# A change to a kernel

A Trainium2 kernel in raw Bass. Each change is traced through the code before it is run; then its result is given, and at the end why.

## The inputs

From the reference program:

~~~python
D_MODEL = 1024
BATCH = 1
SEQ = 1024
DEPTH = 1
CHUNK = 64
HEAD_DIM = 64
NORM_EPS = 1e-6
SB_HEADS = 4
SB_BLOCK = 128
SWA_HEADS = 4
SWA_KV_HEADS = 2
SWA_GROUP = SWA_HEADS // SWA_KV_HEADS
SWA_WINDOW = 128
SWA_WINDOW_CHUNKS = SWA_WINDOW // CHUNK
GLA_HEADS = 4
GLA_DK = 64
GLA_DV = 128
GLA_GATE_RANK = 16
GLA_GATE_TAU = 16.0
SB_W = SB_HEADS * HEAD_DIM
SWA_QW = SWA_HEADS * HEAD_DIM
SWA_KVW = SWA_KV_HEADS * HEAD_DIM
GLA_KW = GLA_HEADS * GLA_DK
GLA_VW = GLA_HEADS * GLA_DV
MIX_W = SB_W + SWA_QW + GLA_VW
IN_SPLITS = (SB_W, SB_W, SB_W, SWA_QW, SWA_KVW, SWA_KVW, GLA_KW, GLA_KW, GLA_VW, GLA_VW, GLA_GATE_RANK)
IN_W = sum(IN_SPLITS)
PEER_HEADS = 8
PEER_KEYS = 128
PEER_EXPERTS = PEER_KEYS * PEER_KEYS
PEER_DQ = 256
PEER_TOPK = 16
PEER_TOKEN_BLOCK = 128
kernel_name = "hybrid_sb_swa_gla_peer_trunk"
F32 = jnp.float32
_drawn_inputs = setup_inputs
def setup_inputs(seed: int = 0) -> dict:
    key = jax.random.key(seed)
    ks = jax.random.split(key, 20)
    n = jax.random.normal
    L, D = DEPTH, D_MODEL
    return {
        "x": n(ks[0], (BATCH, SEQ, D), F32),
        "c": n(ks[1], (BATCH, D), F32),
        "w_ada": n(ks[2], (L, D, 6 * D), F32) * (0.3 * D ** -0.5),
        "b_ada": n(ks[3], (L, 6 * D), F32) * 0.01,
        "g_norm_mix": 1.0 + 0.02 * n(ks[4], (L, D), F32),
        "w_in": n(ks[5], (L, D, IN_W), F32) * D ** -0.5,
        "g_q": 1.0 + 0.02 * n(ks[6], (L, HEAD_DIM), F32),
        "g_k": 1.0 + 0.02 * n(ks[7], (L, HEAD_DIM), F32),
        "sinks": 0.5 * n(ks[8], (L, SWA_HEADS), F32),
        "w_gla_a": n(ks[9], (L, GLA_GATE_RANK, GLA_KW), F32) * GLA_GATE_RANK ** -0.5,
        "b_gla_a": 0.01 * n(ks[10], (L, GLA_KW), F32),
        "g_mix_out": 1.0 + 0.02 * n(ks[11], (L, MIX_W), F32),
        "w_out": n(ks[12], (L, MIX_W, D), F32) * MIX_W ** -0.5,
        "g_norm_ffn": 1.0 + 0.02 * n(ks[13], (L, D), F32),
        "w_peer_q": n(ks[14], (L, D, PEER_HEADS * PEER_DQ), F32) * D ** -0.5,
        "peer_keys": n(ks[15], (L, 2, PEER_KEYS, PEER_DQ // 2), F32) * (PEER_DQ // 2) ** -0.5,
        "peer_u": n(ks[16], (L, PEER_EXPERTS, D), F32) * D ** -0.5,
        "peer_v": n(ks[17], (L, PEER_EXPERTS, D), F32),
    }
def setup_inputs(seed=0):
    import zlib
    import numpy as np
    out = dict(_drawn_inputs(seed))
    spreads = {}
    factors = {'b_ada': 3.414,
     'g_norm_mix': 6.988,
     'g_q': 8.0,
     'g_k': 8.0,
     'sinks': 8.0,
     'w_gla_a': 3.623,
     'b_gla_a': 64.0,
     'g_mix_out': 21.594,
     'g_norm_ffn': 26.198}
    for name, (base, spread) in spreads.items():
        noise = np.random.default_rng([zlib.crc32(name.encode()), seed]).standard_normal(out[name].shape)
        drawn = base * np.exp(spread * noise) if base else spread * noise
        out[name] = __import__('jax').numpy.asarray(drawn.astype(out[name].dtype))
    for name, factor in factors.items():
        out[name] = (out[name] * factor).astype(out[name].dtype)
    return out
~~~

## The kernel

This version passes the check below. Parts that the changes do not touch are left out, as marked.

~~~python
from contextlib import ExitStack
import numpy as np
import concourse.bass as bass
from concourse import mybir
F32 = mybir.dt.float32
F32R = mybir.dt.float32r
U32 = mybir.dt.uint32
ALU = mybir.AluOpType
ACT = mybir.ActivationFunctionType
AX = mybir.AxisListType
P = 128
T = 1024
NT = T // P
D = 1024
KD = D // P
HALF = 512
EPS = 1e-6
HD = 64
H = 4
DV = 128
CHUNK = 64
RANK = 16
TAU = 16.0
PH = 8
KEYS = 128
TOPK = 16
NEG = -1.0e30
SOFT_LINEAR = 30.0
NFM = 8
TMW = 256
NTM = 7
TM_SBV, TM_SWQ, TM_SWK, TM_SWV, TM_GV, TM_GG = 0, 256, 512, 640, 768, 1280
QKG = 6
SWA_ORDER = (0, 2, 1, 3)
NA = 4
NB_TILES = NT - NA
TA = NA * P
TBD = NB_TILES * P
PICKS = P * NA
class Steps:
    def __init__(self, eng, sem):
        self.eng, self.sem, self.n = eng, sem, 0
# ... lines 43 to 56 left out
def allocators(nc, ctx):
    def sb(name, shape, dt=F32):
        return ctx.enter_context(nc.sbuf_tensor(name, shape, dt))
    def ps(name, shape, dt=F32):
        return ctx.enter_context(nc.psum_tensor(name, shape, dt))
    def sem(name):
        TAKEN.append(nc.alloc_semaphore(name))
        return TAKEN[-1]
    return sb, ps, sem
class Norm:
    def __init__(self, nc, ctx, k, src, which, hi, lo, tag):
        sb, ps, sem = allocators(nc, ctx)
        self.nc, self.k, self.src, self.which, self.hi, self.lo = nc, k, src, which, hi, lo
        self.x = sb(tag + "x", [P, 4, D])
        self.square = sb(tag + "square", [P, D])
        self.ssq = sb(tag + "ssq", [P, NT])
        self.std = sb(tag + "std", [P, NT])
        self.rstd = sb(tag + "rstd", [P, NT])
        self.eps = sb(tag + "eps", [P, 1])
        self.xn = sb(tag + "xn", [P, 2, D])
        self.full = sb(tag + "full", [P, 2, KD, P])
        self.turned = ps(tag + "turned", [P, 2, KD, P])
        self.x_in = [sem(tag + f"x_in{b}") for b in range(4)]
        (self.ssq_ready, self.std_ready, self.rstd_ready, self.normed, self.turned_ready, self.full_ready,
         self.hi_ready, self.lo_ready, self.eps_ready) = map(
            sem, [tag + n for n in ("ssq_ready", "std_ready", "rstd_ready", "normed", "turned_ready", "full_ready",
                                    "hi_ready", "lo_ready", "eps_ready")])
    def columns(self, parts, n):
        per = NT // len(parts)
        return parts[n // per][:, :, n % per * P:(n % per + 1) * P]
    def load(self, sp, n):
        if n >= 4:
            sp.wait_ge(self.normed, n - 3)
        sp.dma_start(self.x[:, n % 4], self.src[n * P:(n + 1) * P, :]).then_inc(self.x_in[n % 4], 16)
    def deviation(self, act, n):
        act.wait_ge(self.x_in[n % 4], 16 * (n // 4 + 1))
        if n == 0:
            act.wait_ge(self.eps_ready, 1)
        self.nc.scalar.activation(self.square[:], self.x[:, n % 4], ACT.Square,
                                  accum_out=self.ssq[:, n:n + 1]).then_inc(self.ssq_ready, 1)
        act.wait_ge(self.ssq_ready, n + 1)
        self.nc.scalar.activation(self.std[:, n:n + 1], self.ssq[:, n:n + 1], ACT.Sqrt, bias=self.eps[:, 0:1],
                                  scale=1.0 / D).then_inc(self.std_ready, 1)
    def split_high(self, act, n):
        act.wait_ge(self.full_ready, n + 1)
        self.nc.scalar.activation(self.columns(self.hi, n), self.full[:, n % 2], ACT.Copy).then_inc(self.hi_ready, 1)
    def prepare(self, dve):
        self.nc.vector.memset(self.eps[:], EPS).then_inc(self.eps_ready, 1)
    def normalise(self, dve, n):
        dve.wait_ge(self.std_ready, n + 1)
        dve.wait_ge(self.x_in[n % 4], 16 * (n // 4 + 1))
        self.nc.vector.reciprocal(self.rstd[:, n:n + 1], self.std[:, n:n + 1]).then_inc(self.rstd_ready, 1)
        dve.wait_ge(self.rstd_ready, n + 1)
        if n >= 2:
            dve.wait_ge(self.turned_ready, n - 1)
        self.nc.vector.tensor_scalar(self.xn[:, n % 2], self.x[:, n % 4], self.rstd[:, n:n + 1], None,
                                     ALU.mult).then_inc(self.normed, 1)
    def modulate(self, dve, n):
        dve.wait_ge(self.turned_ready, n + 1)
        if n >= 2:
            dve.wait_ge(self.lo_ready, n - 1)
        for j in range(KD):
            last = self.nc.vector.tensor_scalar(self.full[:, n % 2, j], self.turned[:, n % 2, j],
                                                self.k.scale[:, self.which, j:j + 1],
                                                self.k.shift[:, self.which, j:j + 1], ALU.mult, ALU.add)
        last.then_inc(self.full_ready, 1)
    def split_low(self, pool, n):
        pool.wait_ge(self.hi_ready, n + 1)
        self.nc.gpsimd.tensor_tensor(self.columns(self.lo, n), self.full[:, n % 2],
                                     self.columns(self.hi, n).bitcast(F32), ALU.subtract).then_inc(self.lo_ready, 1)
    def turn(self, pe, n):
        pe.wait_ge(self.normed, n + 1)
        if n >= 2:
            pe.wait_ge(self.full_ready, n - 1)
        for j in range(KD):
            mm = self.nc.tensor.transpose(self.turned[:, n % 2, j], self.xn[:, n % 2, j * P:(j + 1) * P],
                                          self.k.ident[:])
        mm.then_inc(self.turned_ready, 1)
    def on_scalar(self, act):
        self.deviation(act, 0)
        self.deviation(act, 1)
        for n in range(NT):
            if n + 2 < NT:
                self.deviation(act, n + 2)
            self.split_high(act, n)
    def on_vector(self, dve):
        self.normalise(dve, 0)
        self.normalise(dve, 1)
        for n in range(NT):
            self.modulate(dve, n)
            if n + 2 < NT:
                self.normalise(dve, n + 2)
# ... lines 149 to 177 stand in the diff
        norm = Norm(nc, ctx, k, d["x"], 0, (hi,), (lo,), "n1_")
        HJ = KD // 2
        BUF = 4
        c_raw = sb("c_raw", [P, KD])
        c_sig = sb("c_sig", [P, KD])
        c_act = k.c_act
        c_rep = sb("c_rep", [P, KD, P])
        b_col, g_col = k.b_col, k.g_col
        w = sb("w_ada_half", [P, BUF, KD, HALF])
        masked = sb("ada_masked", [P, HJ, P])
        column = sb("ada_column", [P, HJ])
        row = ps("mod_row", [P, BUF, HALF])
        w_in = [sem(f"ada_w_in{b}") for b in range(BUF)]
        const_in, c_in, small_in, c_sig_ready, c_ready, row_ready, row_taken, vec = map(sem, (
# ... lines 192 to 194 left out
        with nc.Block() as block:
            @block.sync
            def _(sp):
                def load_half(i):
                    m, h = halves[i]
                    src = d["w_ada"][:, m * D + h * HALF:m * D + (h + 1) * HALF].rearrange("(k p) n -> p k n", p=P)
                    sp.dma_start(w[:, i % BUF], src).then_inc(w_in[i % BUF], 16)
                sp.dma_start(c_raw[:], d["c_col"]).then_inc(c_in, 16)
                load_half(0)
                for dst, name in constants:
                    sp.dma_start(dst[:], d[name]).then_inc(const_in, 16)
                for dst, name in ((b_col, "b_ada_col"), (g_col, "g_norm_col")):
                    sp.dma_start(dst[:], d[name]).then_inc(small_in, 16)
                for which, dst in enumerate((k.gate1, k.gate2)):
                    sp.dma_start(dst[:], d["b_gate_rep"][:, which]).then_inc(small_in, 16)
# ... lines 210 to 216 left out
            def _(act):
                act.wait_ge(c_in, 16)
                nc.scalar.activation(c_sig[:], c_raw[:], ACT.Sigmoid).then_inc(c_sig_ready, 1)
                norm.on_scalar(act)
            @block.gpsimd
            def _(pool):
                norm.on_gpsimd(pool)
# ... lines 224 to 273 left out
def project_in(nc, k, d, hi, lo, fm, tm, lr_wide):
    with ExitStack() as ctx:
        sb, ps, sem = allocators(nc, ctx)
        raw = sb("w_in_raw", [P, 2, KD * TMW])
        whi = sb("w_in_hi", [P, 2, KD * TMW], F32R)
        wlo = sb("w_in_lo", [P, KD * TMW], F32R)
        out = ps("w_in_out", [P, 2, 2048])
        HJ = KD // 2
        BUFS = 4
# ... lines 283 to 292 left out
        hi_ready, lo_ready, done, evacuated = map(
            sem, ("w_in_hi_ready", "w_in_lo_ready", "w_in_done", "w_in_evacuated"))
# ... lines 295 to 313 left out
        with nc.Block() as block:
# ... lines 315 to 333 left out
            def _(act):
                for n, (kind, j, wide) in enumerate(jobs):
                    act.wait_ge(w_arrived[n % 2], 16 * (n // 2 + 1))
                    if n >= 2:
                        act.wait_ge(done, n - 1)
                    nc.scalar.activation(whi[:, n % 2, 0:KD * wide], raw[:, n % 2, 0:KD * wide],
                                         ACT.Copy).then_inc(hi_ready, 1)
                    if n >= 1:
                        evacuate(act, n - 1, 0)
                evacuate(act, len(jobs) - 1, 0)
# ... lines 344 to 389 left out
            def _(pe):
# ... lines 391 to 403 left out
                for n, (kind, j, wide) in enumerate(jobs):
# ... lines 405 to 411 left out
                    if kind == "tm":
                        for t in range(NT):
                            at = slice(t * P, (t + 1) * P)
                            low_weights_last = [(hi, wh), (lo, wh)] * KD + [(hi, wl)] * KD
                            for i, (a, b) in enumerate(low_weights_last):
                                if t == 0 and i == 2 * KD:
                                    pe.wait_ge(lo_ready, n + 1)
                                kk = i // 2 if i < 2 * KD else i - 2 * KD
                                mm = nc.tensor.matmul(out[:, n % 2, t * TMW:(t + 1) * TMW], a[:, kk, at], b[:, kk],
                                                      start=i == 0, stop=i == 3 * KD - 1)
                    else:
                        for s in range(2):
                            at = slice(s * HALF, (s + 1) * HALF)
                            for i, (a, b) in enumerate([(wh, hi), (wh, lo)] * KD + [(wl, hi)] * KD):
                                if s == 0 and i == 2 * KD:
                                    pe.wait_ge(lo_ready, n + 1)
                                kk = i // 2 if i < 2 * KD else i - 2 * KD
# ... lines 429 to 433 left out
def stick_breaking(nc, k, d, fm, tm, o, w_out):
    units = [(h, j) for h in range(H) for j in range(NT - 1, -1, -1)]
# ... lines 436 to 443 left out
    with ExitStack() as ctx:
        sb, ps, sem = allocators(nc, ctx)
# ... lines 446 to 449 left out
        square = sb("sb_square", [P, 2, D - H * HD])
        head_square = sb("sb_head_square", [P, NT, HD])
        ssq = sb("sb_ssq", [P, NT, 3 * H])
        std = sb("sb_std", [P, NT, 3 * H])
        rstd = sb("sb_rstd", [P, NT, 3 * H])
        eps = sb("sb_eps", [P, 1])
        z = ps("sb_z", [P, DEPTH, T])
        out = ps("sb_out", [P, 2, HALF])
        q_scaled, z_ready, capped, e_ready, l_ready, p_ready, run_ready, logw_ready, w_ready, pv_done, o_out, vec, \
            squared, summed, rooted, rstd_ready, head_summed, head_rooted, scaled, eps_ready = \
            map(sem, ("q_scaled", "z_ready", "capped", "e_ready", "l_ready", "p_ready", "run_ready", "logw_ready",
                      "w_ready", "pv_done", "o_out", "sb_vec", "sb_squared", "sb_summed", "sb_rooted", "sb_rstd_ready",
                      "sb_head_summed", "sb_head_rooted", "sb_scaled", "sb_eps_ready"))
# ... lines 463 to 469 stand in the diff
                    h, j = units[u]
                    rows = slice((h % 2) * HD, (h % 2 + 1) * HD)
                    if u >= DEPTH:
                        pe.wait_ge(w_ready, u - DEPTH + 1)
                    for a, b in banks(j):
                        mm = nc.tensor.matmul(z[:, u % DEPTH, a:b], fm[rows, 2 + h // 2, j * P:(j + 1) * P],
                                              fm[rows, h // 2, a:b], start=True, stop=False, skip_group_check=True)
                    mm.then_inc(z_ready, 1)
                def log_weights(u):
                    h, j = units[u]
                    pe.wait_ge(p_ready, u + 1)
                    for a, b in banks(j):
                        nc.tensor.matmul(z[:, u % DEPTH, a:b], k.neg_tri[:], sp_sb[:, u % 2, a:b], start=False,
# ... lines 483 to 511 left out
            def _(dve):
                s = Steps(dve, vec)
                nc.vector.memset(eps[:], EPS).then_inc(eps_ready, 1)
# ... lines 515 to 654 left out
        sb, ps, sem = allocators(nc, ctx)
        bias = sb("sw_bias", [P, H, W2])
# ... lines 657 to 666 left out
        raw = ps("sw_raw", [P, H, W2])
        turned = ps("sw_turned", [P, 2 * H, P])
# ... lines 669 to 681 left out
            def _(sp):
                sp.dma_start(bias[:], d["swa_bias"]).then_inc(sw_in, 16)
                sp.dma_start(sinks[:], d["sinks_rep"]).then_inc(sw_in, 16)
                sp.dma_start(k.mix_gain[:], d["g_mix_rep"]).then_inc(gain_in, 16)
            @block.gpsimd
            def _(pool):
                pool.wait_ge(gain_in, 16)
                pool.wait_ge(sig_ready, 1)
                for t in range(NT):
                    part = tm[:, t, TM_GG:TM_GG + H * DV]
                    nc.gpsimd.tensor_tensor(part, part, sig[:, t], ALU.mult).then_inc(silu_ready, 1)
                    pool.wait_ge(silu_ready, t + 1)
                    nc.gpsimd.tensor_tensor(part, part, k.mix_gain[:, D - H * DV:D], ALU.mult)
# ... lines 695 to 766 left out
                def turn(m):
                    pe.wait_ge(e_ready, m + 1)
                    if m >= 1:
                        pe.wait_ge(pt_ready, m)
                    for _, half in window(m):
                        for c in range(H):
                            mm = nc.tensor.transpose(turned[:, half * H + c], logit[:, m % 2, c, half * P:(half + 1) * P],
                                                     k.ident[:])
                    mm.then_inc(turned_ready, 1)
# ... lines 776 to 792 left out
def gated_linear(nc, k, d, fm, tm, lr, o):
    NC = T // CHUNK
    with ExitStack() as ctx:
        sb, ps, sem = allocators(nc, ctx)
# ... lines 797 to 812 left out
        ssq = sb("gl_ssq", [P, NT, QKG])
        rstd = sb("gl_rstd", [P, NT, QKG])
        eps = sb("gl_eps", [P, 1])
# ... lines 816 to 829 left out
        with nc.Block() as block:
            @block.sync
            def _(sp):
                for dst, name in ((wa, "w_gla_a"), (ba, "b_gla_col"), (fresh, "chunk_fresh"), (near, "gla_near"),
                                  (gains, "qk_gain_rep")):
                    sp.dma_start(dst[:], d[name]).then_inc(gl_in, 16)
# ... lines 836 to 897 left out
                def prepare(m):
                    update(2 * m)
                    if m < NT - 1:
                        update(2 * m + 1)
                    scores(m)
# ... lines 903 to 934 left out
            def _(dve):
# ... lines 936 to 944 left out
                for g in range(2):
                    dve.wait_ge(soft_ready, g + 1)
                    s.link(nc.vector.scalar_tensor_tensor(pre[:, g], soft[:, g], -1.0, pre[:, g], ALU.mult, ALU.min))
                    nc.vector.tensor_tensor_scan(cum[:, g], fresh[:], pre[:, g], 0.0, ALU.mult,
                                                 ALU.add).then_inc(cum_ready, 1)
                for g in range(2):
# ... lines 951 to 954 left out
                    ends = by_chunk[:, g, :, CHUNK - 1:CHUNK].to_broadcast([P, NC, CHUNK])
                    nc.vector.tensor_tensor(pre[:, g].rearrange("p (n c) -> p n c", c=CHUNK), ends, by_chunk[:, g],
                                            ALU.subtract).then_inc(diff_ready, 1)
                for t in range(NT):
                    dve.wait_ge(square_ready, t + 1)
                    nc.vector.tensor_reduce(ssq[:, t], square[:, t % 2], AX.X, ALU.add).then_inc(ssq_ready, 1)
# ... lines 961 to 963 left out
                def advance(n):
# ... lines 965 to 967 left out
                    for g in range(2):
                        for r in range(2):
                            rows = slice(r * HD, (r + 1) * HD)
                            new = upd[rows, n % 2, g, r * DV:(r + 1) * DV]
                            if n == 0:
                                last = nc.vector.tensor_copy(state[rows, 1, g], new)
                            else:
                                last = nc.vector.scalar_tensor_tensor(state[rows, n + 1, g], state[rows, n, g],
                                                                      decay[rows, g, n:n + 1], new, ALU.mult, ALU.add)
                    last.then_inc(state_ready, 1)
                for m in range(NT):
                    if m == 1:
                        dve.wait_ge(std_ready, 1)
                        nc.vector.reciprocal(rstd[:], ssq[:]).then_inc(rstd_ready, 1)
                    advance(2 * m)
                    if m < NT - 1:
                        advance(2 * m + 1)
                    dve.wait_ge(score_ready, m + 1)
                    if m >= 2:
# ... lines 987 to 1101 stand in the diff
AFTER_HEADS = 8
ROUTED = PH * PER_HEAD + AFTER_HEADS
assert ROUTED + STEPS * PER_STEP == KEYS
class Ahead:
    def __init__(self, nc, ctx, d, hi, lo, acts, tag, base):
        sb, ps, sem = allocators(nc, ctx)
        self.nc, self.src, self.hi, self.lo, self.acts, self.base = nc, d["peer_u"], hi, lo, acts, base
        self.u = sb(tag + "u", [P, 2, KD, P])
        self.uhi = sb(tag + "uhi", [P, 2, KD, P], F32R)
        self.ulo = sb(tag + "ulo", [P, 2, KD, P], F32R)
        self.out = sb(tag + "act", [P, 2, TA])
        self.ps = ps(tag + "dots", [P, 2, TA])
        self.u_in = [sem(tag + "u_in0"), sem(tag + "u_in1")]
        self.stored = [sem(tag + "stored0"), sem(tag + "stored1")]
        self.uhi_ready, self.ulo_ready, self.dots_ready, self.gelu_ready = (
            sem(tag + n) for n in ("uhi_ready", "ulo_ready", "dots_ready", "gelu_ready"))
    def load(self, sp, n, c):
        at = n + self.base
        src = self.src[at] if isinstance(n, int) else self.src[bass.ds(at, 1)].rearrange("a p k i -> (a p) k i")
        sp.dma_start(self.u[:, c], src).then_inc(self.u_in[c], 16)
# ... lines 1122 to 1124 left out
    def load_and_store(self, sp, n, c, more):
# ... lines 1126 to 1129 left out
        at = n + self.base
        dst = self.acts[at] if isinstance(n, int) else self.acts[bass.ds(at, 1)].rearrange("a i t -> (a i) t")
        sp.dma_start(dst, self.out[:, c]).then_inc(self.stored[c], 16)
    def stores_done(self, sp, count):
        for c in range(2):
            sp.wait_ge(self.stored[c], 16 * count // 2)
    def split_high(self, act, n, c, turn, first):
        act.wait_ge(self.u_in[c], 16 * turn + 16)
        if not first:
            act.wait_ge(self.dots_ready, n - 1)
        self.nc.scalar.activation(self.uhi[:, c], self.u[:, c], ACT.Copy).then_inc(self.uhi_ready, 1)
    def split_low(self, eng, n, c, first):
        eng.wait_ge(self.uhi_ready, n + 1)
        if not first:
            eng.wait_ge(self.dots_ready, n - 1)
        eng.tensor_tensor(self.ulo[:, c], self.u[:, c], self.uhi[:, c].bitcast(F32),
                          ALU.subtract).then_inc(self.ulo_ready, 1)
    def dots(self, pe, n, c, first):
# ... lines 1148 to 1150 left out
        for kk in range(KD):
            for b in (self.hi, self.lo):
                self.nc.tensor.matmul(self.ps[:, c], self.uhi[:, c, kk], b[:, kk],
                                      start=kk == 0 and b is self.hi, stop=False)
        pe.wait_ge(self.ulo_ready, n + 1)
        for kk in range(KD):
            mm = self.nc.tensor.matmul(self.ps[:, c], self.ulo[:, c, kk], self.hi[:, kk],
                                       start=False, stop=kk == KD - 1)
        mm.then_inc(self.dots_ready, 1)
    def gelu(self, act, n, c, turn, first):
        act.wait_ge(self.dots_ready, n + 1)
        if not first:
            act.wait_ge(self.stored[c], 16 * turn)
        self.nc.scalar.activation(self.out[:, c], self.ps[:, c], ACT.Gelu).then_inc(self.gelu_ready, 1)
class RouteInputs:
    def __init__(self, nc, ctx, d):
# ... lines 1167 to 1173 stand in the diff
        sp.dma_start(self.iota[:], self.d["iota_rep"][:, 0:TOPK]).then_inc(self.const_in, 16)
def route(nc, k, d, hi, lo, first_T, second_T, gate_T, sparse, acts, inputs):
    ROWS = 3
    SHORT = 4
    WIDE = ROWS * TOPK
    CAND = WIDE + (TOPK - ROWS) * SHORT
    assert all((a + 1) * (b + 1) > TOPK for a in range(ROWS, TOPK) for b in range(SHORT, TOPK))
    LOWEST = -3.0e38
    with ExitStack() as ctx:
        sb, ps, sem = allocators(nc, ctx)
        first_key, second_key, gate = (sb(n, [P, NT, P]) for n in ("first_key", "second_key", "pick_gate"))
        ahead = Ahead(nc, ctx, d, hi[0], lo[0], acts, "ra_", 0)
        expert = sb("ro_expert", [P, NA, P])
        raw, keys, iota, w_in, const_in = inputs.raw, inputs.keys, inputs.iota, inputs.w_in, inputs.const_in
        whi = sb("ro_whi", [P, 2, KD, P], F32R)
        wlo = sb("ro_wlo", [P, 2, KD, P], F32R)
# ... lines 1190 to 1200 left out
        half = sb("ro_half", [P, 2, NT, TOPK])
# ... lines 1202 to 1209 left out
        hi_ready, lo_ready, q_ready, qT_ready, s_ready, score_ready, score_used, shifted_ready, \
            exp_ready, vec = map(sem, ("ro_hi_ready", "ro_lo_ready", "ro_q_ready", "ro_qT_ready",
                                       "ro_s_ready", "ro_score_ready", "ro_score_used", "ro_shifted_ready",
                                       "ro_exp_ready", "ro_vec"))
        turned_ready, copied, picked = sem("ro_turned_ready"), sem("ro_copied"), sem("ro_picked")
# ... lines 1215 to 1444 left out
TB = 64
NB = TBD // TB
TG = 8
def gate_matrix(nc, d, hi, lo, first_T, second_T, gate_T, scratch, acts):
    with ExitStack() as ctx:
        sb, ps, sem = allocators(nc, ctx)
# ... lines 1451 to 1456 left out
        stored = [sem("gm_stored0"), sem("gm_stored1")]
        iota_in, a_hot_ready, prod_ready, placed, b_gated = map(sem, (
            "gm_iota_in", "gm_a_hot_ready", "gm_prod_ready", "gm_placed", "gm_b_gated"))
        GPB = TB // TG
# ... lines 1461 to 1483 left out
            def _(pool):
                def block_pair(step, first):
                    for g in range(GPI):
                        for c in lows_at(g):
                            ahead.split_low(pool, PER_STEP * step + c, c % 2, first and c < 2)
                block_pair(0, True)
                with pool.Fori(1, STEPS) as step:
                    block_pair(step, False)
# ... lines 1492 to 1557 left out
def experts(nc, k, d, hi, lo, total, scratch, acts, sparse, x1, result):
# ... lines 1559 to 1561 left out
    HELD = NY // 2
    PER = PICKS // ST
    assert PER == RING
    with ExitStack() as ctx:
        sb, ps, sem = allocators(nc, ctx)
# ... lines 1567 to 1574 left out
        whi = sb("ex_whi", [P, 2, 2, TBD], F32R)
        wlo = sb("ex_wlo", [P, 2, 2, TBD], F32R)
# ... lines 1577 to 1584 left out
        gated, result_ready, stored = map(sem, ("ex_gated", "ex_result_ready", "ex_stored"))
# ... lines 1586 to 1590 left out
        rows = d["peer_v"].rearrange("a i d -> (a i) d")
        places = acts[:].rearrange("a i t -> (a i t)").unsqueeze(1)
        picks, weights, gates = (a[:].rearrange("p q t -> p (q t)") for a in (sparse.place, pick, sparse.gate))
        which = sparse.row[:].rearrange("p q t -> p (q t)")
# ... lines 1595 to 1604 left out
        with nc.Block() as block:
# ... lines 1606 to 1733 left out
            def _(dve):
# ... lines 1735 to 1762 left out
                def add_row(s, i, first):
# ... lines 1764 to 1771 left out
                    nc.vector.scalar_tensor_tensor(total[:, t], ring[:, i], weights[:, bass.ds(PER * s + i, 1)],
                                                   total[:, t], ALU.mult, ALU.add).then_inc(row_added, 1)
                nc.vector.memset(total[:, 0:NA], 0.0).then_inc(zeroed, 1)
# ... lines 1775 to 1797 left out
                def finish(t):
                    if t in range(NA, NA + HELD // 2):
                        for half in range(2):
                            at = slice(half * HALF, (half + 1) * HALF)
                            last = nc.vector.tensor_tensor(total[:, t, at], held[:, 2 * (t - NA) + half],
                                                           k.gate2[:, at], ALU.mult)
                    else:
                        last = nc.vector.tensor_tensor(total[:, t], total[:, t], k.gate2[:], ALU.mult)
                    last.then_inc(gated, 1)
                    dve.wait_ge(gated, t + 1)
                    dve.wait_ge(x1_in[t], 16)
                    nc.vector.tensor_tensor(total[:, t], total[:, t], ring[:, t], ALU.add).then_inc(result_ready, 1)
                dve.wait_ge(y_added, HELD * (ST - 1))
                dve.wait_ge(row_added, PICKS)
                for t in range(NT):
                    if t < HELD:
                        add(ST - 1, t, False)
                    if t == NA:
                        dve.wait_ge(held_ready, HELD * ST)
                        dve.wait_ge(y_added, HELD * ST)
                    finish(t)
class Kept:
# ... lines 1820 to 1826 stand in the diff
        self.gate = sb("sp_gate", [P, P, NA])
def trunk(nc, d, out):
    TAKEN.clear()
    x1 = nc.dram_tensor("x1_scratch", [T, D], F32)
    gates = nc.dram_tensor("gate_scratch", [NB, P, KEYS, TB], F32)
    acts = nc.dram_tensor("act_scratch", [KEYS, P, TA], F32)
    with ExitStack() as ctx:
        sb, ps, sem = allocators(nc, ctx)
        k = Kept()
        k.ident = sb("ident", [P, P])
# ... lines 1837 to 1878 stand in the diff
    def rep(a, shape):
        return np.ascontiguousarray(np.broadcast_to(a, shape))
    def col(a):
        return np.ascontiguousarray(np.asarray(a).reshape(-1, P).T)
    x = {n: np.asarray(a) for n, a in inputs.items()}
    order = np.array(SWA_ORDER)
    w_in = x["w_in"][0]
    cuts = np.cumsum([0, 256, 256, 256, 256, 128, 128, 256, 256, 512, 512, RANK])
    sb_q, sb_k, sb_v, sw_q, sw_k, sw_v, gl_q, gl_k, gl_v, gl_g, gl_r = (
        w_in[:, a:b] for a, b in zip(cuts[:-1], cuts[1:]))
    sw_q = sw_q.reshape(D, H, HD)[:, order].reshape(D, H * HD)
    def blocks(w, wide):
        return np.ascontiguousarray(w.reshape(KD, P, -1, wide).transpose(2, 1, 0, 3).reshape(-1, P, KD * wide))
# ... lines 1892 to 1897 left out
    bias = np.where(((chunk_gap == 0) | (chunk_gap == 1))[:, None, :], -slopes[None, :, None] * dist[:, None, :], NEG)
# ... lines 1899 to 1936 left out
~~~

## The check

Each version is built for the chip and then run in the instruction-level simulator with its race detector on. The run must end, and the outputs must be finite and agree with the reference within bounds. A version can fail by a data race, a semaphore race, a deadlock, NaN or inf, wrong values, a read of memory that it has not written, or a refusal by the build. The simulator fills memory that was never written with NaN and refuses most reads of bytes that still belong to an earlier tile.

## Change 1, to the kernel above

~~~diff
--- before.py
+++ after.py
@@ -149,29 +149,6 @@
     def on_gpsimd(self, pool):
         for n in range(NT):
             self.split_low(pool, n)
-def modulated_norm(nc, k, src, which, hi, lo, tag, load_ahead):
-    with ExitStack() as ctx:
-        norm = Norm(nc, ctx, k, src, which, hi, lo, tag)
-        with nc.Block() as block:
-            @block.sync
-            def _(sp):
-                for n in range(NT):
-                    norm.load(sp, n)
-                load_ahead(sp)
-            @block.scalar
-            def _(act):
-                norm.on_scalar(act)
-            @block.vector
-            def _(dve):
-                norm.prepare(dve)
-                norm.on_vector(dve)
-            @block.gpsimd
-            def _(pool):
-                norm.on_gpsimd(pool)
-            @block.tensor
-            def _(pe):
-                for n in range(NT):
-                    norm.turn(pe, n)
 def adaln_and_norm(nc, k, d, constants, hi, lo):
     with ExitStack() as ctx:
         sb, ps, sem = allocators(nc, ctx)
@@ -463,7 +440,7 @@
         with nc.Block() as block:
             @block.sync
             def _(sp):
-                w_out.load(sp, 0)
+                w_out.load(sp, 0, w_out.first[0])
             @block.tensor
             def _(pe):
                 def scores(u):
@@ -987,115 +964,202 @@
                         dve.wait_ge(out_ready, m - 1)
                     nc.vector.copy_predicated(att[:, m % 2], near[:].unsqueeze(1).unsqueeze(1).to_broadcast([P, 2, 2, P]),
                                               scores_in[m % 2]).then_inc(att_ready, 1)
+def split_in_place(nc, ctx, name, shape, side="left"):
+    start = nc.sbuf_base
+    raw = ctx.enter_context(nc.sbuf_tensor(name, shape, F32, side=side))
+    low = nc.alloc_sbuf_tensor_at(name + "_low", shape, F32R, offset=nc.sbuf_top if side == "right" else start)
+    return raw, low
 class OutWeights:
-    def __init__(self, d, raw, arrived):
-        self.d, self.raw, self.arrived = d, raw, arrived
-    def load(self, sp, half):
-        sp.dma_start(self.raw[:], self.d["w_out"][:, half * HALF:(half + 1) * HALF]
+    def __init__(self, d, first, arrived):
+        self.d, self.first, self.arrived = d, first, arrived
+    def load(self, sp, half, dst):
+        sp.dma_start(dst[:], self.d["w_out"][:, half * HALF:(half + 1) * HALF]
                      .rearrange("(k p) n -> p k n", p=P)).then_inc(self.arrived, 16)
-def project_out(nc, k, d, o, w_out, x1):
+def project_out_and_norm(nc, k, d, o, w_out, x1, his, los, load_ahead):
     with ExitStack() as ctx:
         sb, ps, sem = allocators(nc, ctx)
-        full = sb("po_full", [P, 2, KD, P])
-        hi = sb("po_hi", [P, KD, T], F32R)
-        lo = sb("po_lo", [P, KD, T], F32R)
-        raw, w_in = w_out.raw, w_out.arrived
+        SLOTS = 3
+        PIECES = 4
+        KQ = KD // PIECES
+        hi = sb("po_hi", [P, 2, KD, P], F32R)
+        lo = sb("po_lo", [P, 2, KD, P], F32R)
+        second, second_low = split_in_place(nc, ctx, "po_w_second", [P, KD, HALF])
+        raw, wlo = (w_out.first[0], second), (w_out.first[1], second_low)
         whi = sb("po_whi", [P, 2, KD, HALF], F32R)
-        wlo = sb("po_wlo", [P, 2, KD, HALF], F32R)
-        x = sb("po_x", [P, 2, HALF])
-        gated = sb("po_gated", [P, 2, HALF])
+        x = sb("po_x", [P, SLOTS, D])
+        ssq, std, rstd = (sb("po_" + n, [P, NT]) for n in ("ssq", "std", "rstd"))
+        eps = sb("po_eps", [P, 1])
         turned = ps("po_turned", [P, 2, KD, P])
         y = ps("po_y", [P, 2, HALF])
-        x_in = [sem("po_x_in0"), sem("po_x_in1")]
-        stored = [sem("po_stored0"), sem("po_stored1")]
-        turned_ready, full_ready, hi_ready, lo_ready, whi_ready, wlo_ready, y_ready, gated_ready, x1_ready \
-            = map(sem, ("po_turned_ready", "po_full_ready", "po_hi_ready", "po_lo_ready",
-                               "po_whi_ready", "po_wlo_ready", "po_y_ready", "po_gated_ready", "po_x1_ready"))
-        units = [(s, t) for s in range(2) for t in range(NT)]
-        def rows(a, s, t):
-            return a[t * P:(t + 1) * P, s * HALF:(s + 1) * HALF]
+        turned2 = ps("po_turned2", [P, KD, P])
+        x_in = [sem(f"po_x_in{b}") for b in range(SLOTS)]
+        turned_ready, hi_ready, lo_ready, whi_ready, wlo_ready, y_ready, gated_ready, x1_ready, stored, \
+            ssq_ready, std_ready, rstd_ready, normed, turned2_ready, full_ready, hi2_ready, lo2_ready, eps_ready \
+            = map(sem, ("po_turned_ready", "po_hi_ready", "po_lo_ready", "po_whi_ready", "po_wlo_ready", "po_y_ready",
+                        "po_gated_ready", "po_x1_ready", "po_stored", "n2_ssq_ready", "n2_std_ready", "n2_rstd_ready",
+                        "n2_normed", "n2_turned_ready", "n2_full_ready", "n2_hi_ready", "n2_lo_ready", "n2_eps_ready"))
+        units = [(s, 2 * p + b) for p in range(NT // 2) for s in range(2) for b in range(2)]
+        ends = [units.index((1, t)) for t in range(NT)]
+        def rows(a, t):
+            return a[t * P:(t + 1) * P, :]
+        def columns(parts, t):
+            return parts[t // NA][:, :, t % NA * P:(t % NA + 1) * P]
+        def slot(t):
+            return x[:, t % SLOTS]
+        def blocks(t):
+            return x[:, t % SLOTS].rearrange("p (k c) -> p k c", k=KD)
         with nc.Block() as block:
             @block.sync
             def _(sp):
-                for n, (s, t) in enumerate(units):
-                    if n == 2:
-                        sp.wait_ge(wlo_ready, 1)
-                        w_out.load(sp, 1)
-                    if n >= 2:
-                        sp.wait_ge(stored[n % 2], n // 2 * 16)
-                    sp.dma_start(x[:, n % 2], rows(d["x"], s, t)).then_inc(x_in[n % 2], 16)
+                w_out.load(sp, 1, raw[1])
+                for t in range(NT):
+                    if t >= SLOTS:
+                        sp.wait_ge(lo2_ready, t - SLOTS + 1)
+                    sp.dma_start(slot(t), rows(d["x"], t)).then_inc(x_in[t % SLOTS], 16)
+                load_ahead(sp)
             @block.gpsimd
             def _(pool):
-                for n, (s, t) in enumerate(units):
-                    pool.wait_ge(x1_ready, n + 1)
-                    pool.dma_start(rows(x1, s, t), x[:, n % 2]).then_inc(stored[n % 2], 16)
-                for b in range(2):
-                    pool.wait_ge(stored[b], 16 * len(units) // 2)
+                def store(t):
+                    pool.wait_ge(x1_ready, ends[t] + 1)
+                    pool.dma_start(rows(x1, t), o[:, t]).then_inc(stored, 16)
+                def split_low(t):
+                    pool.wait_ge(hi2_ready, t + 1)
+                    nc.gpsimd.tensor_tensor(columns(los, t), blocks(t), columns(his, t).bitcast(F32),
+                                            ALU.subtract).then_inc(lo2_ready, 1)
+                for p in range(0, NT, 2):
+                    store(p)
+                    store(p + 1)
+                    split_low(p)
+                    split_low(p + 1)
+                pool.wait_ge(stored, 16 * NT)
             @block.scalar
             def _(act):
-                def split_w(s):
-                    act.wait_ge(w_in, 16 * (s + 1))
-                    nc.scalar.activation(whi[:, s], raw[:], ACT.Copy).then_inc(whi_ready, 1)
-                split_w(0)
-                for n in range(NT):
-                    if n == NT - 2:
-                        split_w(1)
-                    act.wait_ge(turned_ready, n + 1)
-                    if n >= 2:
-                        act.wait_ge(lo_ready, n - 1)
-                    nc.scalar.activation(full[:, n % 2], turned[:, n % 2], ACT.Copy).then_inc(full_ready, 1)
-                    act.wait_ge(full_ready, n + 1)
-                    nc.scalar.activation(hi[:, :, n * P:(n + 1) * P], full[:, n % 2], ACT.Copy).then_inc(hi_ready, 1)
+                def split_w(s, q):
+                    if q == 0:
+                        act.wait_ge(w_out.arrived, 16 * (s + 1))
+                    at = slice(q * KQ, (q + 1) * KQ)
+                    nc.scalar.activation(whi[:, s, at], raw[s][:, at], ACT.Copy).then_inc(whi_ready, 1)
+                def split_high(t):
+                    act.wait_ge(turned_ready, t + 1)
+                    if t >= 2:
+                        act.wait_ge(y_ready, ends[t - 2] + 1)
+                    nc.scalar.activation(hi[:, t % 2], turned[:, t % 2], ACT.Copy).then_inc(hi_ready, 1)
+                def deviation(t):
+                    act.wait_ge(x1_ready, ends[t] + 1)
+                    nc.scalar.activation(slot(t), o[:, t], ACT.Square, accum_out=ssq[:, t:t + 1]).then_inc(ssq_ready, 1)
+                    act.wait_ge(ssq_ready, t + 1)
+                    nc.scalar.activation(std[:, t:t + 1], ssq[:, t:t + 1], ACT.Sqrt, bias=eps[:, 0:1],
+                                         scale=1.0 / D).then_inc(std_ready, 1)
+                def modulated_high(t):
+                    act.wait_ge(full_ready, t + 1)
+                    nc.scalar.activation(columns(his, t), blocks(t), ACT.Copy).then_inc(hi2_ready, 1)
+                split_w(0, 0)
+                split_high(0)
+                for q in range(1, PIECES):
+                    split_w(0, q)
+                split_high(1)
+                for q in range(PIECES):
+                    split_w(1, q)
+                act.wait_ge(eps_ready, 1)
+                for p in range(0, NT, 2):
+                    if p:
+                        modulated_high(p - 2)
+                        modulated_high(p - 1)
+                    for t in (p, p + 1):
+                        if t + 2 < NT:
+                            split_high(t + 2)
+                        deviation(t)
+                modulated_high(NT - 2)
+                modulated_high(NT - 1)
             @block.vector
             def _(dve):
-                def split_w(s):
-                    dve.wait_ge(whi_ready, s + 1)
-                    nc.vector.tensor_tensor(wlo[:, s], raw[:], whi[:, s].bitcast(F32), ALU.subtract).then_inc(wlo_ready, 1)
+                def split_w(s, q):
+                    dve.wait_ge(whi_ready, PIECES * s + q + 1)
+                    at = slice(q * KQ, (q + 1) * KQ)
+                    nc.vector.tensor_tensor(wlo[s][:, at], raw[s][:, at], whi[:, s, at].bitcast(F32),
+                                            ALU.subtract).then_inc(wlo_ready, 1)
+                def split_low(t):
+                    dve.wait_ge(hi_ready, t + 1)
+                    if t >= 2:
+                        dve.wait_ge(y_ready, ends[t - 2] + 1)
+                    nc.vector.tensor_tensor(lo[:, t % 2], turned[:, t % 2], hi[:, t % 2].bitcast(F32),
+                                            ALU.subtract).then_inc(lo_ready, 1)
                 def residual(n):
                     s, t = units[n]
+                    at = slice(s * HALF, (s + 1) * HALF)
                     dve.wait_ge(y_ready, n + 1)
-                    nc.vector.tensor_tensor(gated[:, n % 2], y[:, n % 2], k.gate1[:, s * HALF:(s + 1) * HALF],
-                                            ALU.mult).then_inc(gated_ready, 1)
+                    nc.vector.tensor_tensor(o[:, t, at], y[:, n % 2], k.gate1[:, at], ALU.mult).then_inc(gated_ready, 1)
                     dve.wait_ge(gated_ready, n + 1)
-                    dve.wait_ge(x_in[n % 2], 16 * (n // 2 + 1))
-                    nc.vector.tensor_tensor(x[:, n % 2], x[:, n % 2], gated[:, n % 2], ALU.add).then_inc(x1_ready, 1)
-                split_w(0)
-                for n in range(NT):
-                    dve.wait_ge(hi_ready, n + 1)
-                    at = slice(n * P, (n + 1) * P)
-                    nc.vector.tensor_tensor(lo[:, :, at], full[:, n % 2], hi[:, :, at].bitcast(F32),
-                                            ALU.subtract).then_inc(lo_ready, 1)
-                    if n >= 2:
-                        residual(n - 2)
-                split_w(1)
-                residual(NT - 2)
-                residual(NT - 1)
-                for n in range(NT, 2 * NT):
-                    residual(n)
+                    dve.wait_ge(x_in[t % SLOTS], 16 * (t // SLOTS + 1))
+                    nc.vector.tensor_tensor(o[:, t, at], o[:, t, at], x[:, t % SLOTS, at], ALU.add).then_inc(x1_ready, 1)
+                def normalise(t):
+                    dve.wait_ge(std_ready, t + 1)
+                    nc.vector.reciprocal(rstd[:, t:t + 1], std[:, t:t + 1]).then_inc(rstd_ready, 1)
+                    dve.wait_ge(rstd_ready, t + 1)
+                    nc.vector.tensor_scalar(slot(t), o[:, t], rstd[:, t:t + 1], None, ALU.mult).then_inc(normed, 1)
+                def modulate(t):
+                    dve.wait_ge(turned2_ready, t + 1)
+                    for j in range(KD):
+                        last = nc.vector.tensor_scalar(blocks(t)[:, j], turned2[:, j], k.scale[:, 1, j:j + 1],
+                                                       k.shift[:, 1, j:j + 1], ALU.mult, ALU.add)
+                    last.then_inc(full_ready, 1)
+                nc.vector.memset(eps[:], EPS).then_inc(eps_ready, 1)
+                split_w(0, 0)
+                split_low(0)
+                for q in range(1, PIECES):
+                    split_w(0, q)
+                split_low(1)
+                for q in range(PIECES):
+                    split_w(1, q)
+                for p in range(0, NT, 2):
+                    for b in range(2):
+                        residual(2 * p + b)
+                        if p:
+                            modulate(p - 2 + b)
+                    for b in range(2):
+                        residual(2 * p + 2 + b)
+                        if p + b + 2 < NT:
+                            split_low(p + b + 2)
+                        normalise(p + b)
+                modulate(NT - 2)
+                modulate(NT - 1)
             @block.tensor
             def _(pe):
-                def turn(n):
-                    if n >= 2:
-                        pe.wait_ge(full_ready, n - 1)
+                def turn(t):
+                    if t >= 2:
+                        pe.wait_ge(lo_ready, t - 1)
                     for j in range(KD):
-                        mm = nc.tensor.transpose(turned[:, n % 2, j], o[:, n, j * P:(j + 1) * P], k.ident[:])
+                        mm = nc.tensor.transpose(turned[:, t % 2, j], o[:, t, j * P:(j + 1) * P], k.ident[:])
                     mm.then_inc(turned_ready, 1)
+                def turn_normed(t):
+                    pe.wait_ge(normed, t + 1)
+                    if t:
+                        pe.wait_ge(full_ready, t)
+                    for j in range(KD):
+                        mm = nc.tensor.transpose(turned2[:, j], slot(t)[:, j * P:(j + 1) * P], k.ident[:])
+                    mm.then_inc(turned2_ready, 1)
                 turn(0)
                 turn(1)
                 for n, (s, t) in enumerate(units):
-                    if n < NT:
-                        pe.wait_ge(lo_ready, n + 1)
-                    if t == 0:
-                        pe.wait_ge(wlo_ready, s + 1)
+                    if s == 0:
+                        pe.wait_ge(lo_ready, t + 1)
                     if n >= 2:
                         pe.wait_ge(gated_ready, n - 1)
                     for kk in range(KD):
-                        for a, b in ((hi, whi), (hi, wlo), (lo, whi)):
-                            mm = nc.tensor.matmul(y[:, n % 2], a[:, kk, t * P:(t + 1) * P], b[:, s, kk],
-                                                  start=kk == 0 and a is hi and b is whi, stop=kk == KD - 1 and a is lo)
+                        if t == 0 and kk % KQ == 0:
+                            pe.wait_ge(wlo_ready, PIECES * s + kk // KQ + 1)
+                        for a, b in ((hi, whi[:, s]), (hi, wlo[s]), (lo, whi[:, s])):
+                            mm = nc.tensor.matmul(y[:, n % 2], a[:, t % 2, kk], b[:, kk],
+                                                  start=kk == 0 and a is hi and b is not wlo[s],
+                                                  stop=kk == KD - 1 and a is lo)
                     mm.then_inc(y_ready, 1)
-                    if n + 2 < NT:
-                        turn(n + 2)
+                    if s == 0:
+                        if t + 2 < NT:
+                            turn(t + 2)
+                        if t >= 2:
+                            turn_normed(t - 2)
+                turn_normed(NT - 2)
+                turn_normed(NT - 1)
 PER_HEAD = 6
 PER_STEP = 18
 STEPS = 4
@@ -1167,7 +1231,7 @@
         sb, ps, sem = allocators(nc, ctx)
         self.d = d
         self.raw, self.keys, self.iota = sb("ro_raw", [P, 2, KD, P]), sb("ro_keys", [P, 2, KEYS]), sb("ro_iota", [P, TOPK])
-        self.w_in, self.const_in = sem("ro_w_in"), sem("ro_const_in")
+        self.w_in, self.const_in = nc.alloc_semaphore("ro_w_in"), nc.alloc_semaphore("ro_const_in")
     def load(self, sp):
         sp.dma_start(self.raw[:], self.d["w_peer_q"][0]).then_inc(self.w_in, 16)
         sp.dma_start(self.keys[:], self.d["peer_keys_T"]).then_inc(self.const_in, 16)
@@ -1820,7 +1884,8 @@
     pass
 class Sparse:
     def __init__(self, nc, ctx):
-        sb = allocators(nc, ctx)[0]
+        def sb(name, shape, dt=F32):
+            return ctx.enter_context(nc.sbuf_tensor(name, shape, dt, side="right"))
         self.token = sb("sp_token", [P, NA])
         self.row = sb("sp_row", [P, P, NA], U32)
         self.place = sb("sp_place", [P, P, NA], U32)
@@ -1837,42 +1902,45 @@
         k.shift, k.scale = sb("shift", [P, 2, KD]), sb("scale", [P, 2, KD])
         k.gate2 = sb("gate2", [P, D])
         with ExitStack() as mix:
-            sbm = allocators(nc, mix)[0]
+            def sbm(name, shape, dt=F32):
+                return mix.enter_context(nc.sbuf_tensor(name, shape, dt, side="right"))
             k.gate1 = sbm("gate1", [P, D])
             k.c_act, k.b_col, k.g_col = sbm("c_act", [P, KD]), sbm("b_col", [P, 6, KD]), sbm("g_col", [P, 2, KD])
             names = ("ident", "neg_tri", "neg_ones", "sb_far", "sb_near")
-            k.neg_tri, k.neg_ones, k.sb_far, k.sb_near = (sbm(n, [P, P]) for n in names[1:])
-            constants = tuple(zip((k.ident, k.neg_tri, k.neg_ones, k.sb_far, k.sb_near), names))
             with ExitStack() as parts:
+                sbp = allocators(nc, parts)[0]
+                k.neg_tri, k.neg_ones, k.sb_far, k.sb_near = (sbp(n, [P, P]) for n in names[1:])
+                constants = tuple(zip((k.ident, k.neg_tri, k.neg_ones, k.sb_far, k.sb_near), names))
                 with ExitStack() as normed:
                     hi, lo = (normed.enter_context(nc.sbuf_tensor(n, [P, KD, T], F32R, side="right"))
                               for n in ("h_hi", "h_lo"))
                     adaln_and_norm(nc, k, d, constants, hi, lo)
-                    sbp = allocators(nc, parts)[0]
                     fm = sbp("fm", [P, NFM, T])
                     tm = sbp("tm", [P, NT, NTM * TMW])
                     lr = sbp("lr", [P, T])
                     project_in(nc, k, d, hi, lo, fm, tm, lr)
-                o = mix.enter_context(nc.sbuf_tensor("mix_out", [P, NT, D], F32, side="right"))
+                o = sbm("mix_out", [P, NT, D])
                 gated_linear(nc, k, d, fm, tm, lr[0:RANK], o)
                 k.mix_gain = sbp("mix_gain", [P, D])
-                w_out = OutWeights(d, mix.enter_context(nc.sbuf_tensor("w_out_half", [P, KD, HALF], F32, side="right")),
-                                   sem("w_out_arrived"))
+                w_out = OutWeights(d, split_in_place(nc, mix, "w_out_first", [P, KD, HALF], "right"), sem("w_out_arrived"))
                 sliding_window(nc, k, d, tm, o)
                 stick_breaking(nc, k, d, fm, tm, o, w_out)
-            project_out(nc, k, d, o, w_out, x1)
+            hi_b, lo_b = sb("h2_hi_b", [P, KD, TBD], F32R), sb("h2_lo_b", [P, KD, TBD], F32R)
+            picks = ctx.enter_context(ExitStack())
+            sbp = allocators(nc, picks)[0]
+            hi_a, lo_a = sbp("h2_hi_a", [P, KD, TA], F32R), sbp("h2_lo_a", [P, KD, TA], F32R)
+            routing = picks.enter_context(ExitStack())
+            first = RouteInputs(nc, routing, d)
+            project_out_and_norm(nc, k, d, o, w_out, x1, (hi_a, hi_b), (lo_a, lo_b), first.load)
         recycle(nc)
         sparse = Sparse(nc, ctx)
-        hi_b, lo_b = sb("h2_hi_b", [P, KD, TBD], F32R), sb("h2_lo_b", [P, KD, TBD], F32R)
-        with ExitStack() as picks:
-            sbp = allocators(nc, picks)[0]
-            hi_a, lo_a = sbp("h2_hi_a", [P, KD, TA], F32R), sbp("h2_lo_a", [P, KD, TA], F32R)
-            first_T, second_T, gate_T = (sbp(n, [P, TBD]) for n in ("first_T", "second_T", "gate_T"))
-            with ExitStack() as routing:
-                first = RouteInputs(nc, routing, d)
-                modulated_norm(nc, k, x1, 1, (hi_a, hi_b), (lo_a, lo_b), "n2_", first.load)
-                route(nc, k, d, (hi_a, hi_b), (lo_a, lo_b), first_T, second_T, gate_T, sparse, acts, first)
-            gate_matrix(nc, d, hi_a, lo_a, first_T, second_T, gate_T, gates, acts)
+        picked = picks.enter_context(ExitStack())
+        first_T, second_T, gate_T = (picked.enter_context(nc.sbuf_tensor(n, [P, TBD], F32, side="right"))
+                                     for n in ("first_T", "second_T", "gate_T"))
+        route(nc, k, d, (hi_a, hi_b), (lo_a, lo_b), first_T, second_T, gate_T, sparse, acts, first)
+        routing.close()
+        gate_matrix(nc, d, hi_a, lo_a, first_T, second_T, gate_T, gates, acts)
+        picks.close()
         total = sb("total", [P, NT, D])
         experts(nc, k, d, hi_b, lo_b, total, gates, acts, sparse, x1, out)
 def _layout(inputs):
~~~

### Trace

1. Hunks, in order.
- `modulated_norm` goes, with its block and waits.
- `stick_breaking`: sync calls `w_out.load(sp, 0, w_out.first[0])`, still on `w_out_arrived`.
- `split_in_place` gives an F32 tensor and an F32R tensor over the same bytes.
- `project_out_and_norm` replaces `project_out`: 3 slots of `x`, 2-slot `hi`/`lo`, two weight halves, PSUM `turned`, `y`, `turned2`, 21 semaphores, and the second norm inside it.
- `RouteInputs` takes its semaphores from `nc.alloc_semaphore`, outside `TAKEN`.
- `Sparse`, the `mix` tensors and `first_T` and its peers move to the right side. `hi_b`, `lo_b`, `hi_a`, `lo_a` and the route inputs are allocated before the projection.

2. PSUM. `turned` is 2·8·128·4 = 8192 B, `y` 4096 B, `turned2` 4096 B: 16384 B, exactly eight banks. Slot 0 of `turned` has two banks, slot 1 two, each half of `y` one, and `turned2` two, so no two share a bank.

3. SBUF total during the projection, in bytes per partition.
- Left: `ident` 512, `shift`/`scale` 128, `gate2` 4096, `hi_b`+`lo_b` 32768, `hi_a`+`lo_a` 32768, route inputs 8192+1024+64, `po_hi`+`po_lo` 16384, `po_w_second` 16384, `po_whi` 32768, `po_x` 12288, statistics and eps 100. Sum 157476.
- Right: `gate1` 4096, columns 288, `mix_out` 32768, `w_out_first` 16384. Sum 53536.
- Total 211012, against about 208 KiB, the usable size the Trainium skill's page on SBUF gives. It fits by about 1,800 B, before any padding.

4. Unit order. `units` is (0,0),(0,1),(1,0),(1,1),(0,2),(0,3),(1,2),(1,3)…, so `ends` = 2,3,6,7,10,11,14,15. The vector loop calls `residual` 0,1,2,3 for p=0, 4,5,6,7 for p=2, and 12 to 15 for p=6. It visits every n in order, so `gated_ready` and `x1_ready` equal n+1.

5. Could the first trips deadlock? PE does turn(0), turn(1), then n=0 needs `lo_ready`≥1 and `wlo_ready` 1 to 4; ACT and DVE both run split_w(0,0), tile 0, split_w(0,1..3), tile 1, split_w(1,*). n=2 needs `wlo_ready` 5 to 8 and `gated_ready`≥1. n=4 needs `lo_ready`≥3: `split_low(2)` follows `residual(2)` and needs `split_high(2)`, which waits `y_ready`≥3, made by n=2. The chain advances.

6. Middle trip. After n=5 PE runs turn_normed(1), waiting `normed`≥2 and `full_ready`≥1. DVE runs `modulate(0)` after `residual(4)`, and n=4 preceded turn_normed(0), so it can go. `residual(5)` needs x tile 3, whose load waits `lo2_ready`≥1: modulate(0), modulated_high(0), Pool split_low(0) after store(1) (`x1_ready`≥4). All precede it. For the last trips, `residual(13)` needs tile 7, hence `lo2_ready`≥5, hence `modulate(4)`, which the loop puts after `residual(12)`. The tail modulates 6 and 7 after turn_normed(6) and (7). No cycle.

7. Are slots of `x` overwritten early? `deviation(t)` writes Square into `slot(t)` after `x1_ready` ≥ ends[t]+1, so both halves have been added. `normalise` waits `std_ready`, behind `ssq_ready`. `modulate` waits `turned2_ready`, so PE has read it. The reload waits `lo2_ready`, which lies behind ACT's `hi2_ready`. Closed by `sp.wait_ge(self...)`'s counterpart here, `sp.wait_ge(lo2_ready, t - SLOTS + 1)`.

8. `o` is overwritten by `residual` at tile t only after `y_ready` of a matmul that used that tile's transpose. Between the multiply and the add stands `dve.wait_ge(gated_ready, n + 1)`. Pool's store and ACT's Square only read the finished tile. `hi`/`lo` reuse waits `y_ready` ≥ ends[t-2]+1; `turned` reuse waits `lo_ready`≥t-1, after ACT's read as well; `y` reuse waits `gated_ready`≥n-1; `turned2` waits `full_ready`≥t.

9. In-place weights. For piece q, DVE waits `whi_ready` ≥ 4s+q+1, then reads and writes the same elements. ACT's later pieces touch other bytes. The `start` flag: `b is not wlo[s]` compares the very tuple element, so only the (hi, whi) matmul at kk=0 starts the group. Operands are legal: each subtraction has at most one PSUM input, and Pool touches SBUF only.

10. Right-side lifetimes: `mix` closes after the block, where Pool has waited `16 * NT` on `stored`, so `Sparse` may take those bytes. `routing` closes before `hi_a`, in stack order. The route inputs' semaphores are outside `TAKEN`; the body of `recycle` is left out.

11. Removed waits. The old sync code had `sp.wait_ge(wlo_ready, 1)` before `w_out.load(sp, 1)`. That put load 1 after ACT's wait for 16 and thus after load 0 landed. The buffer reason for it is gone, since load 1 now has its own bytes. Is its semaphore reason gone too? Both loads still do `.then_inc(self.arrived, 16)`.

12. Now sync issues load 0 in `stick_breaking` with no wait printed after it in that sync function, and load 1 is the first instruction of the next block's sync function. ACT waits `16 * (s + 1)`: 16 for half 0, with load 1 possibly in flight. Nothing printed makes SP see load 0's completion before it issues load 1; a block end would join engines, and no printed line makes it wait for a DMA.

13. Same SP queue: does that order them? The Trainium skill's DMA page says completion is not FIFO per issuing engine, that a semaphore gets separate increments from up to 16 engines, and that two in-flight DMAs on one semaphore can let a wait pass early. So 16 may be met by a mixture, and ACT could read unlanded `raw[0]`. The other shared counters printed here, such as `stored`, are awaited at their full total; `x_in` has one semaphore per slot, reloaded after consumption. This one has an intermediate wait with unordered increments.

14. In simulated time load 0 probably lands long before, so values would likely be right. Ordering by happens-before is still missing, and a detector of semaphore races looks at that.

15. Weighing: space, deadlock, buffers and PSUM close. What remains is `w_out_arrived`, awaited at 16 while load 1's increments are unordered with that wait. It is present on every schedule as a missing order. The forecast is a semaphore race, with some doubt over whether a block's end orders outstanding DMAs.

Verdict before the run: it fails with a semaphore race (chance of passing: 27 in 100).

### Result

The version failed with a semaphore race.

~~~text
SemaphoreRace: Activation (I-5116) waits for semaphore $165 w_out_arrived >= 16, which can be met by SP (I-3831) (incremented it to 16) and also by SP (I-5061) (incremented it to 32): on hardware the wait may pass after either.
~~~

## Trying a fix

Steps 11 to 13 found this. SP (I-3831) is load 0, SP (I-5061) is load 1, and Activation (I-5116) is `split_w(0, 0)` waiting for 16 on $165. A repair has to make SP see load 0 complete before issuing load 1; one counter then still serves both.

~~~diff
--- before.py
+++ after.py
@@ -1012,4 +1012,5 @@
             @block.sync
             def _(sp):
+                sp.wait_ge(w_out.arrived, 16)
                 w_out.load(sp, 1, raw[1])
                 for t in range(NT):
~~~

Load 1's increments now follow all 16 of load 0's, which are the ones that ACT's first wait counts, so they cannot meet it. The wait for 32 counts both loads. SP waits only on a DMA issued in the earlier block, so no cycle forms, and no bytes or semaphores are added. What remains is a second fault hidden by the first, in the aliased weights, the moved allocations or the left-out body of `recycle`; steps 3 to 10 make that unlikely. Chance of passing: 86 in 100.

The patched version passed the check.

The run confirms that SP's wait for 16 between the loads removes the race; the patched version was not run on a chip. It cures the fault, since load 1's increments now follow those that ACT's wait for 16 counts. It gives up a possible overlap of load 1, and of the `x` loads queued behind it, with a load 0 still in flight. The try's "has to" is too strict: a semaphore for each half, or load 1 issued after ACT's wait for 16, would also remove the race.

## Why change 1 failed

For a wait for at least a count of one DMA's increments, another DMA's increment that the wait did not count is safe only if it is ordered after the wait or after the increments that it counted. The Trainium skill's DMA page gives the hazard: a wait on a semaphore shared by two DMAs in flight can pass before the earlier one has landed.

Before the change, `sp.wait_ge(wlo_ready, 1)` lay behind ACT's wait for 16 and so ordered the counter as well as the buffer. A chip could read unlanded weights only if load 0 were still in flight when load 1 is issued; with the stick-breaking block between them this is likely rare.

The trace in hindsight. The forecast was right, and steps 11 to 13 decided it. Recounted: the space sum is 157476 + 53536 = 211012 bytes, about 1,800 under the usable size of about 212,800; `ends` is 2, 3, 6, 7, 10, 11, 14, 15; there are 3 + 18 = 21 semaphores. Step 1 is too wide on the `mix` tensors: `neg_tri`, `neg_ones`, `sb_far` and `sb_near` go to `parts`, not to the right side, and `mix_out` and the first `w_out` half were on the right already. Step 14's timing is a guess that no run measured. Step 13's remark on other shared counters is too wide: it holds for `stored` at `16 * NT` in `project_out_and_norm`, but the waits on `gl_in`, `sw_in`, `const_in` and `small_in` are left out, and per-slot counters such as `w_arrived` are awaited at intermediate values. Step 10 leaves `recycle` unseen; the patched version passed with it as it stands. The first result settles step 15's doubt: the block's end did not order the outstanding DMA for the checker.

To carry over. When a change gives a second DMA its own buffer and drops the wait before it, check whether that wait also kept its increments apart from an intermediate wait on a semaphore that both DMAs raise.
